# A change to a kernel

A Trainium2 kernel in Tile. Each change is traced through the code before it is run; then its result is given, and at the end why.

## The inputs

From the reference program:

~~~python
D_MODEL = 1024
BATCH = 1
SEQ = 512
DEPTH = 1
D_MIX = D_MODEL
D_NSA = D_MIX // 2
D_CONV = D_MIX - D_NSA
HEAD_DIM = 64
N_HEADS = D_NSA // HEAD_DIM
N_KV = 2
REP = N_HEADS // N_KV
KV_W = N_KV * HEAD_DIM
N_GATES = 3 * N_HEADS
D_IN = D_NSA + 6 * KV_W + N_GATES + 3 * D_CONV
L_CMP = 32
S_CMP = 16
L_SLC = 64
N_SEL = 16
WINDOW = 512
Q_BLOCK = 128
CMP_HIDDEN = 256
CONV_W = 3
D_FF = 2816
N_BUCKETS = 32
MAX_DIST = 128
RMS_EPS = 1e-6
NEG = -1e30
FORCE_BONUS = 1e4
kernel_name = "hybrid_nsa_shortconv_convffn_block"
_drawn_inputs = setup_inputs
def setup_inputs(seed: int = 0) -> dict:
    key = jax.random.key(seed)
    ks = jax.random.split(key, 20)
    def nrm(k, shape, scale):
        return jax.random.normal(k, shape, jnp.float32) * scale
    return {
        'x': nrm(ks[0], (BATCH, SEQ, D_MODEL), 1.0),
        'norm_mix_pre': 1.0 + nrm(ks[1], (DEPTH, D_MODEL), 0.05),
        'norm_mix_post': 1.0 + nrm(ks[2], (DEPTH, D_MODEL), 0.05),
        'norm_ffn_pre': 1.0 + nrm(ks[3], (DEPTH, D_MODEL), 0.05),
        'norm_ffn_post': 1.0 + nrm(ks[4], (DEPTH, D_MODEL), 0.05),
        'w_in': nrm(ks[5], (DEPTH, D_MODEL, D_IN), D_MODEL ** -0.5),
        'pe_cmp_k': nrm(ks[6], (DEPTH, L_CMP, HEAD_DIM), 0.5),
        'pe_cmp_v': nrm(ks[7], (DEPTH, L_CMP, HEAD_DIM), 0.5),
        'w_cmp_k1': nrm(ks[8], (DEPTH, L_CMP * HEAD_DIM, CMP_HIDDEN), (L_CMP * HEAD_DIM) ** -0.5),
        'w_cmp_k2': nrm(ks[9], (DEPTH, CMP_HIDDEN, HEAD_DIM), CMP_HIDDEN ** -0.5),
        'w_cmp_v1': nrm(ks[10], (DEPTH, L_CMP * HEAD_DIM, CMP_HIDDEN), (L_CMP * HEAD_DIM) ** -0.5),
        'w_cmp_v2': nrm(ks[11], (DEPTH, CMP_HIDDEN, HEAD_DIM), CMP_HIDDEN ** -0.5),
        'rel_bias': nrm(ks[12], (N_HEADS, N_BUCKETS), 0.5),
        'conv_mix_w': nrm(ks[13], (DEPTH, CONV_W, D_CONV), CONV_W ** -0.5),
        'w_out': nrm(ks[14], (DEPTH, D_MIX, D_MODEL), D_MIX ** -0.5),
        'w_ffn_up': nrm(ks[15], (DEPTH, D_MODEL, 2 * D_FF), D_MODEL ** -0.5),
        'ffn_conv_w': nrm(ks[16], (DEPTH, CONV_W, 2 * D_FF), CONV_W ** -0.5),
        'w_ffn_down': nrm(ks[17], (DEPTH, D_FF, D_MODEL), D_FF ** -0.5),
    }
def setup_inputs(seed=0):
    import zlib
    import numpy as np
    out = dict(_drawn_inputs(seed))
    spreads = {}
    factors = {'pe_cmp_k': 3.597}
    for name, (base, spread) in spreads.items():
        noise = np.random.default_rng([zlib.crc32(name.encode()), seed]).standard_normal(out[name].shape)
        drawn = base * np.exp(spread * noise) if base else spread * noise
        out[name] = jnp.asarray(drawn.astype(out[name].dtype))
    for name, factor in factors.items():
        out[name] = (out[name] * factor).astype(out[name].dtype)
    return out
~~~

## The kernel

This version passes the check below.

~~~python
import math
from contextlib import ExitStack
from itertools import chain
import numpy as np
import concourse.bass as bass
import concourse.tile as tile
from concourse import mybir
from concourse._compat import with_exitstack
from concourse.masks import make_identity
F32 = mybir.dt.float32
F32R = mybir.dt.float32r
AF = mybir.ActivationFunctionType
ALU = mybir.AluOpType
AX = mybir.AxisListType
S = 512
D = 1024
P = 128
NT = S // P
KT = D // P
HD = 64
NH = 8
NG = 2
NB = 32
NCMP = 31
DFF = 2816
NF = DFF // P
EPS = 1e-6
BIG = 1e30
TRV, OLD, PTAP = 3, 1, ()
CB = lambda m, s, p: s
CS = lambda n, i, g, bs: i > 0 and g == 1 and bs[0] == 0
FEXP, FIN = 1.0, 0.5
NWARM, NB1, PRB = 13, 3, 3
LOADS = "T0 w T1 T2 w T3 T4 T5 w T6 T7", "x0 x1 v x2 x3 s0", "s1"
POOL_LO = {f"c1_{c}" for c in range(0, 8, 2)} | {"v1"}
T_TILES = 20
def f32(ap):
    return ap.bitcast(F32)
class Stream:
    def __init__(self, nc, raw, ring, items, loads=3, splits=2):
        self.nc, self.raw, self.ring, self.items = nc, raw, ring, items
        self.loads, self.splits = loads, splits
        self.raws, self.tiles = [], []
        self.at = 0
        self.pool_lo = set()
        self.other = {}
    def _load(self):
        n = len(self.raws)
        src, cols, name = self.items[n][:3]
        t = self.raw.tile([P, 1024], F32, tag="raw", name=f"raw_{name}")
        self.nc.sync.dma_start(t[:, :cols], src)
        self.raws.append(t)
    def _split(self):
        n = len(self.tiles)
        _, cols, name = self.items[n][:3]
        pool, tag, bufs = self.other.get(name, (self.ring, "ring", None))
        t = pool.tile([P, 2, 1024], F32R, tag=tag, bufs=bufs, name=f"w_{name}")
        self.nc.scalar.activation(t[:, 0, :cols], self.raws[n][:, :cols], AF.Copy)
        eng = self.nc.gpsimd if name in self.pool_lo else self.nc.vector
        eng.tensor_tensor(t[:, 1, :cols], self.raws[n][:, :cols], f32(t[:, 0, :cols]),
                                     op=ALU.subtract)
        self.tiles.append(t)
    def ahead(self, splits, loads):
        last = len(self.items)
        while len(self.tiles) < min(self.at + splits, last):
            while len(self.raws) <= len(self.tiles):
                self._load()
            self._split()
        while len(self.raws) < min(self.at + loads, last):
            self._load()
    def next(self, ahead=None):
        ahead = self.splits if ahead is None else ahead
        self.ahead(1, 1)
        t = self.tiles[self.at]
        self.at += 1
        self.ahead(ahead, ahead + self.loads)
        return t
@with_exitstack
def block_kernel(ctx: ExitStack, tc: tile.TileContext, a, out):
    nc = tc.nc
    MM = nc.tensor.matmul
    act = nc.scalar.activation
    const = ctx.enter_context(tc.tile_pool(name="const", bufs=1))
    rawp = ctx.enter_context(tc.tile_pool(name="rawp", bufs=3))
    ringp = ctx.enter_context(tc.tile_pool(name="ringp", bufs=4))
    hpool = ctx.enter_context(tc.tile_pool(name="hpool", bufs=1))
    ps = ctx.enter_context(tc.tile_pool(name="ps", bufs=1, space=bass.MemoryType.PSUM))
    dram = ctx.enter_context(tc.tile_pool(name="dram", bufs=1, space=bass.MemoryType.DRAM))
    def bank(tag, bufs, name):
        return ps.tile([P, 512], F32, tag=tag, bufs=bufs, name=name)
    mm_bank = lambda name: bank("mm", 3, name)
    sc_bank = lambda name: bank("sc", 2, name)
    pt_bank = lambda name: bank("pt", 2, name)
    o_bank = lambda name: bank("o", 1, name)
    def split(hi, lo, src):
        act(hi, src, AF.Copy)
        nc.vector.tensor_tensor(lo, src, f32(hi), op=ALU.subtract)
    VK = [0, 2, 5, KT]
    items = [(a["w_v"][:, 280 * VK[n]:280 * VK[n + 1]], 280 * (VK[n + 1] - VK[n]), f"v{n}") for n in range(3)]
    wt = lambda n, name: (a["w_t"][n].rearrange("p k c -> p (k c)"), 1024, name)
    c1 = lambda c: (a["w_c1"][c].rearrange("p l c -> p (l c)"), 1024, f"c1_{c}")
    items += [wt(2, "k0"), wt(3, "k1"), wt(4, "q0"), wt(5, "q1"), wt(0, "c0"), wt(1, "c1")]
    items += [c1(0), c1(1), wt(6, "q2"), c1(2), c1(3), wt(7, "q3")] + [c1(c) for c in range(4, 8)]
    items += [wt(n, f"t{n}") for n in range(8, T_TILES)]
    OK = [4, 5, 6, 7, 0, 1, 2, 3]
    items += [(a["w_o"][k * P:(k + 1) * P, :], 1024, f"o{k}") for k in OK]
    UP = [m + h * NF for m in range(NF) for h in range(2)]
    items += [(a["w_u"][m].rearrange("p k c -> p (k c)"), 1024, f"u{m}") for m in UP]
    items += [(a["w_d"][f * P:(f + 1) * P, :], 1024, f"d{f}") for f in range(NF)]
    W = Stream(nc, rawp, ringp, items)
    W.pool_lo |= POOL_LO
    def mm3(dst, wh, wl, xh, xl, first, last):
        MM(dst, wh, xh, start=first, stop=False)
        MM(dst, wh, xl, start=False, stop=False)
        MM(dst, wl, xh, start=False, stop=last)
    opool_cm = tc.tile_pool(name="opool", bufs=2)
    opool = opool_cm.__enter__()
    ph1_cm = tc.tile_pool(name="ph1", bufs=1)
    ph1 = ph1_cm.__enter__()
    def r16(name, dt=F32):
        return ph1.tile([P, 4096], dt, tag="r16", bufs=3, name=name)
    def t2(name):
        return ph1.tile([P, 520], F32, tag="t2", bufs=3, name=name)
    startup = tc.manual_schedule()
    startup.__enter__()
    first = const.tile([P, 1], F32, name="first")
    nc.vector.memset(first, 0.0)
    act(first, first, AF.Exp)
    gT = const.tile([P, KT], F32, name="gT")
    nc.sync.dma_start(gT, a["g_mix_pre"])
    xT = r16("xT").rearrange("p (k s) -> p k s", k=KT)
    xt = r16("xt").rearrange("p (t d) -> p t d", t=NT)
    oh = t2("oh")
    relT = const.tile([NB, NH], F32, name="relT")
    nc.sync.dma_start(oh[:NB, :S], a["onehot"])
    nc.sync.dma_start(relT, a["relT"])
    zero = ph1.tile([P, S], F32R, tag="pth", bufs=2, name="zero")
    nc.vector.memset(f32(zero), 0.0)
    wu = mm_bank("wu")
    for n in range(NWARM):
        MM(wu, zero[:, :P], zero, start=n == 0, stop=n == NWARM - 1)
    vec = t2("vec")
    vbig = ph1.tile([NH, P], F32, tag="gz", bufs=1, name="vbig")
    nc.gpsimd.memset(vbig, BIG)
    vd = dram.tile([NH, 640], F32, name="vd")
    vrows = [dram.tile([P, 4 * 640], F32, name=f"vrows{n}") for n in range(2)]
    def load(what):
        if what == "w":
            W.ahead(0, len(W.raws) + 1)
        elif what == "v":
            nc.sync.dma_start(vd[:, :S], vec[:NH, :S])
            nc.sync.dma_start(vd[:, S:], vbig)
        elif what[0] == "s":
            n = int(what[1])
            nc.sync.dma_start(vrows[n], bass.AP(tensor=vd.tensor, offset=vd.offset + n * 4 * 640,
                                                ap=[[0, P], [1, 4 * 640]]))
        elif what[0] == "T":
            k = int(what[1])
            nc.sync.dma_start(xT[:, k, :], a["xT"][k * P:(k + 1) * P, :])
        else:
            t = int(what[1])
            nc.sync.dma_start(xt[:, t, :], a["x"][t * P:(t + 1) * P, :])
    for what in LOADS[0].split():
        load(what)
    mhalf = const.tile([P, 1], F32, name="mhalf")
    nc.gpsimd.memset(mhalf, -0.5)
    ident = const.tile([P, P], F32, name="ident")
    make_identity(nc, ident)
    zc = [ph1.tile([P, NH, 32], F32, name=f"zc{n}") for n in range(2)]
    bd = ph1.tile([P, 2, 4, P], F32R, name="bd")
    for z in zc:
        nc.gpsimd.memset(z, 0.0)
    nc.gpsimd.memset(f32(bd), 0.0)
    G = const.tile([P, NT, 24], F32, name="G")
    KC = const.tile([P, 2, NG, 32], F32R, name="KC")
    VC = const.tile([P, NG, 2, HD], F32R, name="VC")
    def rstd_of(sa, sb, name):
        r = const.tile([P, 1], F32, tag="rstd", bufs=4, name=name)
        if sb is None:
            nc.gpsimd.tensor_scalar(r, sa, 1.0, EPS, op0=ALU.mult, op1=ALU.add)
        else:
            nc.gpsimd.tensor_scalar(r, sa, sb, EPS, op0=ALU.add, op1=ALU.add)
        nc.gpsimd.tensor_tensor(r, r, mhalf, op=ALU.pow)
        return r
    def stat(name):
        return const.tile([P, 2], F32, tag="stat", bufs=8, name=name)
    hT = hpool.tile([P, 2, KT, S], F32R, name="hT", tag="hT")
    def transposes(t, q, src, name):
        tr = pt_bank(f"tr_{name}_{t}_{q}")
        for k in range(4):
            nc.tensor.transpose(tr[:, k * P:(k + 1) * P],
                                src[:, (4 * q + k) * P:(4 * q + k + 1) * P], ident)
        return tr.rearrange("p (k c) -> p k c", k=4)
    def split_turned(dst, t, q, tr):
        split(dst[:, 0, 4 * q:4 * q + 4, t * P:(t + 1) * P], dst[:, 1, 4 * q:4 * q + 4, t * P:(t + 1) * P], tr)
    def transposed(dst, t, src, name):
        for q in range(2):
            split_turned(dst, t, q, transposes(t, q, src, name))
    V2 = ph1.tile([P, NT, 2, NG, 2, HD], F32R, name="V2")
    R = const.tile([P, 2, NT], F32, name="R")
    Rb = ph1.tile([P, S], F32, name="Rb")
    ones = ph1.tile([P, P], F32, tag="ptl", bufs=2, name="ones")
    nc.gpsimd.memset(ones, 1.0)
    pvs = [o_bank("pv0"), sc_bank("pv1"), sc_bank("pv2"), pt_bank("pv3")]
    wv = []
    for k in range(KT):
        act(hT[:, 0, k, :], xT[:, k, :], AF.Copy, scale=gT[:, k:k + 1])
        nc.vector.scalar_tensor_tensor(hT[:, 1, k, :], xT[:, k, :], gT[:, k:k + 1], f32(hT[:, 0, k, :]),
                                       op0=ALU.mult, op1=ALU.subtract)
        if k == NB1:
            pb = mm_bank("pb")
            MM(pb[:NH, :], relT, oh[:NB, :S], start=True, stop=True)
            act(vec[:NH, :S], pb[:NH, :], AF.Copy, scale=-1.0)
            for what in LOADS[1].split():
                load(what)
        if k == 6:
            W.ahead(1, 1)
        if k in VK:
            wv.append(W.next(0))
        w, kk = wv[-1], k - VK[len(wv) - 1]
        mv = w[:, :, kk * 280:kk * 280 + 280]
        for t in range(NT):
            pv, tok = pvs[t][:, :280], slice(t * P, (t + 1) * P)
            MM(pv, hT[:, 0, k, tok], mv[:, 0], start=k == 0, stop=False)
            MM(pv, hT[:, 1, k, tok], mv[:, 0], start=False, stop=False)
            MM(pv, hT[:, 0, k, tok], mv[:, 1], start=False, stop=k == KT - 1)
    dgs = ph1.tile([P, S], F32, tag="pth", bufs=2, name="dgs")
    for what in LOADS[2].split():
        load(what)
    def square1(t):
        ss = stat(f"ss_{t}")
        act(xt[:, t, :], xt[:, t, :], AF.Square, scale=1.0 / 32.0, accum_out=ss[:, 0:1])
        nc.gpsimd.tensor_scalar(ss[:, 0:1], ss[:, 0:1], 1.0, EPS, op0=ALU.mult, op1=ALU.add)
        nc.gpsimd.tensor_tensor(R[:, 0, t:t + 1], ss[:, 0:1], mhalf, op=ALU.pow)
        nc.vector.tensor_scalar(dgs[:, t * P:(t + 1) * P], ident, R[:, 0, t:t + 1], None, op0=ALU.mult)
    def proj_steps(p, w, k0=0, k1=KT):
        for k in range(k0, k1):
            c = slice(k * P, (k + 1) * P)
            mm3(p, w[:, 0, c], w[:, 1, c], hT[:, 0, k, :], hT[:, 1, k, :], k == 0, k == KT - 1)
            yield
    def proj(name, ahead=None):
        p = mm_bank(f"pp_{name}")
        for _ in proj_steps(p, W.next(ahead)):
            pass
        return p
    W.ahead(2, 3)
    for t in range(NT):
        square1(t)
    W.ahead(3, 3)
    pk = [proj("k0", 0), proj("k1", 0)]
    pq = pt_bank("pp_q0")
    wq = W.next(0)
    W.ahead(1, 2)
    for _ in proj_steps(pq, wq, 0, PRB):
        pass
    prb = mm_bank("prb")
    MM(prb, ones, dgs, start=True, stop=True)
    act(Rb, prb, AF.Copy)
    for _ in proj_steps(pq, wq, PRB, KT):
        pass
    nc.vector.tensor_scalar(R[:, 1], R[:, 0], -1.0, None, op0=ALU.mult)
    U = r16("U").rearrange("p (h u) -> p h u", h=NH)
    for n, v in enumerate(vrows):
        nc.sync.dma_start(U[:, 4 * n:4 * n + 4, :], bass.AP(tensor=v.tensor, offset=v.offset + P - 1,
                                                            ap=[[4 * 640 - 1, P], [640, 4], [1, S]]))
    def v_out(t):
        pv = pvs[t]
        r = R[:, 0, t:t + 1]
        src = pv[:, :256].rearrange("p (b d) -> p b d", d=HD)
        v2 = V2[:, t].rearrange("p b g s d -> p (b g) s d")
        act(v2[:, :, 0, :], src, AF.Copy, scale=r)
        nc.vector.scalar_tensor_tensor(v2[:, :, 1, :], src, r, f32(v2[:, :, 0, :]), op0=ALU.mult, op1=ALU.subtract)
        e = const.tile([P, 24], F32, tag="ge", bufs=2, name=f"ge_{t}")
        act(e, pv[:, 256:280], AF.Exp, scale=R[:, 1, t:t + 1])
        nc.vector.tensor_scalar(e, e, 1.0, None, op0=ALU.add)
        nc.vector.reciprocal(G[:, t, :], e)
    startup.__exit__(None, None, None)
    convw = const.tile([P, 4, 3], F32, name="convw")
    ffnw = const.tile([P, 2 * NF, 3], F32, name="ffnw")
    peT = const.tile([P, 2, 16], F32, name="peT")
    nc.sync.dma_start(peT, a["pe"])
    nc.sync.dma_start(convw, a["conv_w"])
    nc.sync.dma_start(ffnw, a["ffn_w"])
    rmask = const.tile([P, 1], F32, name="rmask")
    nc.gpsimd.memset(rmask, 1.0)
    nc.gpsimd.memset(rmask[:NCMP], 0.0)
    def normed(p, name):
        t = t2(name)[:, :S]
        nc.vector.tensor_tensor(t, p, Rb, op=ALU.mult)
        return t
    KK = r16("KK", F32R).rearrange("p (g s j b c) -> p g s j b c", g=NG, s=2, j=NT, b=2)
    for b in range(2):
        t = normed(pk[b], f"kt{b}")
        for g in range(NG):
            own = slice(g * HD, (g + 1) * HD)
            oth = slice((1 - g) * HD, (2 - g) * HD)
            src = t[own, :].rearrange("p (j c) -> p j c", j=NT)
            split(KK[own, g, 0, :, b, :], KK[own, g, 1, :, b, :], src)
            nc.sync.dma_start(f32(KK[oth, g, :, :, b, :]), f32(KK[own, g, :, :, b, :]))
    for t in range(NT):
        v_out(t)
    Q2 = r16("Q2", F32R).rearrange("p (h t) -> p h t", h=NH)
    def queries(qa, p):
        p = normed(p, f"qt{qa}")
        for e in range(2):
            own = slice(e * HD, (e + 1) * HD)
            oth = slice((1 - e) * HD, (2 - e) * HD)
            h = 2 * qa + e
            act(Q2[own, h, :], p[own, :], AF.Copy, scale=-0.125)
            nc.vector.scalar_tensor_tensor(Q2[oth, h, :], p[own, :], -0.125, f32(Q2[own, h, :]),
                                           op0=ALU.mult, op1=ALU.subtract)
    queries(0, pq)
    queries(1, proj("q1"))
    X = opool.tile([P, 16, 2, 2, NG, 32], F32R, tag="o16", name="X")
    nc.vector.memset(f32(X[:, :, :, :, :, NCMP:]), 0.0)
    def blocks(kv, p):
        p = normed(p, f"ct{kv}")
        for lh in range(2):
            x32 = ph1.tile([P, 8, NG, 32], F32, tag="t2", bufs=3, name=f"x32_{kv}_{lh}")
            for lp in range(2):
                for g in range(NG):
                    src = p[g * HD:(g + 1) * HD, :]
                    v = bass.AP(tensor=src.tensor, offset=src.offset + lp + 16 * lh,
                                ap=[src.ap[0], [2, 8], [16, NCMP]])
                    pev = peT[lp * HD:(lp + 1) * HD, kv, lh * 8:lh * 8 + 8]
                    nc.vector.tensor_tensor(
                        x32[lp * HD:(lp + 1) * HD, :, g, :NCMP], v,
                        pev[:, :, None].to_broadcast([HD, 8, NCMP]), op=ALU.add)
            ls = slice(lh * 8, lh * 8 + 8)
            split(X[:, ls, kv, 0, :, :NCMP], X[:, ls, kv, 1, :, :NCMP], x32[:, :, :, :NCMP])
    phs = {}
    def hidden_steps(c):
        if c == 0:
            phs[0] = mm_bank("ph")
        w = W.next()
        for l in range(2):
            l2 = 2 * c + l
            for kv in range(2):
                xs = X[:, l2, kv].rearrange("p s g n -> p (s g n)")
                for s in range(2):
                    cc = slice(l * 512 + kv * 256, l * 512 + kv * 256 + 256)
                    MM(phs[0][:, kv * 256:kv * 256 + 256], xs, w[:, s, cc],
                       start=l2 == 0 and kv == 0 and s == 0, stop=l2 == 15 and kv == 1 and s == 1)
            yield
    def second_layer():
        w2 = ph1.tile([P, 2, 2, HD], F32, tag="gz", bufs=1, name="w2")
        nc.sync.dma_start(w2, a["w_c2"])
        ph = phs[0]
        g1 = t2("g1")
        act(g1[:HD, :S], ph[HD:, :], AF.Copy)
        nc.vector.tensor_tensor(g1[:HD, :S], ph[:HD, :], g1[:HD, :S], op=ALU.add)
        act(g1[:HD, :S], g1[:HD, :S], AF.Gelu_apprx_tanh)
        pg = pt_bank("pg")
        for n in range(4):
            nc.tensor.transpose(pg[:, n * HD:(n + 1) * HD], g1[:HD, n * P:(n + 1) * P], ident[:HD, :HD])
        GT = ph1.tile([P, 2, HD], F32, tag="t2", bufs=3, name="GT")
        GV = ph1.tile([P, 2, NG, 4, 32], F32, tag="t2", bufs=3, name="GV")
        pgv = pg[:, :256].rearrange("p (v f c) -> p v f c", v=2, f=2)
        nc.vector.tensor_copy(GT, pgv[:, 0])
        for g in range(NG):
            nc.vector.tensor_copy(GV[:, :, g], pgv[:, 1, :, None, 32 * g:32 * g + 32].to_broadcast([P, 2, 4, 32]))
        pc = pt_bank("pc")
        for hf in range(2):
            MM(pc[:HD, :HD], w2[:, hf, 0, :], GT[:, hf, :], start=hf == 0, stop=hf == 1)
        split(KC[:HD, 0], KC[:HD, 1], pc[:HD, :HD].rearrange("p (g n) -> p g n", g=NG))
        nc.sync.dma_start(f32(KC[HD:]), f32(KC[:HD]))
        for g in range(NG):
            pvc = pt_bank(f"pvc{g}")
            for hf in range(2):
                MM(pvc[:, :HD], GV[:, hf, g].rearrange("p r n -> p (r n)"), w2[:, hf, 1, :],
                   start=hf == 0, stop=hf == 1)
            split(VC[:, g, 0, :], VC[:, g, 1, :], pvc[:, :HD])
    def pre_steps():
        for kv in range(2):
            p = mm_bank(f"pp_c{kv}")
            yield from proj_steps(p, W.next())
            blocks(kv, p)
        yield from hidden_steps(0)
        yield from hidden_steps(1)
        for qa in (2, 3):
            p = mm_bank(f"pp_q{qa}")
            yield from proj_steps(p, W.next())
            queries(qa, p)
            if qa == 2:
                yield from hidden_steps(2)
                yield from hidden_steps(3)
        for c in range(4, 8):
            yield from hidden_steps(c)
        second_layer()
        yield
    oTc = opool.tile([P, 2, 4, S], F32R, tag="o16", name="oTc")
    oTn = opool.tile([P, 2, 4, S], F32R, tag="o16", name="oTn")
    def conv_steps():
        for c in range(4):
            pcg = mm_bank(f"pcg{c}")
            yield from proj_steps(pcg, W.next())
            z = t2(f"cz{c}")
            nc.vector.tensor_tensor(z[:, 2:S + 2], pcg, Rb, op=ALU.mult)
            nc.gpsimd.memset(z[:, :2], 0.0)
            pxt = mm_bank(f"pxt{c}")
            yield from proj_steps(pxt, W.next())
            nc.vector.tensor_tensor(z[:, 2:S + 2], pxt, z[:, 2:S + 2], op=ALU.mult)
            nc.gpsimd.tensor_tensor(z[:, 2:S + 2], z[:, 2:S + 2], Rb, op=ALU.mult)
            t = t2(f"ct{c}")
            nc.gpsimd.tensor_scalar(t[:, :S], z[:, 2:S + 2], convw[:, c, 2:3], 1.0, op0=ALU.mult, op1=ALU.mult)
            for tap in (1, 0):
                (nc.gpsimd if tap in PTAP else nc.vector).scalar_tensor_tensor(t[:, :S], z[:, tap:S + tap], convw[:, c, tap:tap + 1], t[:, :S],
                                               op0=ALU.mult, op1=ALU.add)
            nc.gpsimd.tensor_tensor(t[:, :S], t[:, :S], Rb, op=ALU.mult)
            pbg = mm_bank(f"pbg{c}")
            yield from proj_steps(pbg, W.next())
            nc.vector.tensor_tensor(t[:, :S], pbg, t[:, :S], op=ALU.mult)
            split(oTc[:, 0, c, :], oTc[:, 1, c, :], t[:, :S])
    filler = chain(pre_steps(), conv_steps())
    def fill(n):
        for _ in range(n):
            next(filler, None)
    zs = {}
    pcs = {}
    def compressed_scores(i, h0, h1):
        if i not in pcs:
            pcs[i] = CB(mm_bank, sc_bank, pt_bank)(f"pcs{i}")
        pcv = pcs[i].rearrange("p (h s n) -> p h s n", h=NH, s=2)
        for h in range(h0, h1):
            MM(pcv[:, h], Q2[:, h, i * P:(i + 1) * P], KC[:, :, h // 4, :],
               start=True, stop=True)
    def compressed_softmax(i):
        nv = 8 * i + 7
        z = zs[i] = zc[i % 2]
        if i < 2:
            nc.gpsimd.memset(z[:, :, nv:], 0.0)
        pcv = pcs[i].rearrange("p (h s n) -> p h s n", h=NH, s=2)
        zv = z[:, :, :nv]
        u0 = 384 - P * i + 31
        uv = U[:, :, u0:u0 + 16 * (nv - 1) + 1:16]
        nc.vector.tensor_tensor(zv, pcv[:, :, 0, :nv], uv, op=ALU.add)
        nc.vector.tensor_tensor(zv, pcv[:, :, 1, :nv], zv, op=ALU.add)
        m = const.tile([P, NH], F32, tag="cm", bufs=2, name=f"cm{i}")
        nc.vector.tensor_reduce(m, zv, axis=AX.X, op=ALU.min)
        nc.vector.tensor_tensor(zv, zv, m[:, :, None].to_broadcast([P, NH, nv]), op=ALU.subtract)
        act(zv, zv, AF.Exp, scale=-1.0)
        sm = const.tile([P, NH], F32, tag="csm", bufs=2, name=f"csm{i}")
        nc.vector.tensor_reduce(sm, zv, axis=AX.X, op=ALU.add)
        nc.vector.reciprocal(sm, sm)
        gv = G[:, i, :].rearrange("p (h b) -> p h b", b=3)[:, :, 0]
        nc.vector.tensor_tensor(sm, sm, gv, op=ALU.mult)
        if i == 0:
            nc.vector.tensor_scalar(sm, sm, rmask, None, op0=ALU.mult)
        nc.vector.tensor_tensor(zv, zv, sm[:, :, None].to_broadcast([P, NH, nv]), op=ALU.mult)
    class Part:
        def __init__(self, i, g, bs):
            self.i, self.g, self.bs, self.n = i, g, bs, f"{i}{g}{bs[0]}"
            self.p, self.nk = {}, P * (i + 1)
            nb = len(bs)
            self.sums = const.tile([P, 4, nb], F32, tag=f"sums{nb}", bufs=2, name=f"sums{self.n}")
            self.mins = const.tile([P, 4, nb], F32, tag=f"mins{nb}", bufs=2, name=f"mins{self.n}")
        def score(self, r):
            i, g, nk = self.i, self.g, self.nk
            h = 4 * g + r
            q = Q2[:, h, i * P:(i + 1) * P]
            sc = sc_bank(f"sc{self.n}{r}")
            p = self.p[r] = ph1.tile([P, S], F32, tag="P", bufs=8, name=f"P{self.n}{r}")
            n = nk * len(self.bs)
            for s in range(2):
                k = KK[:, g, s, :i + 1, self.bs[0], :] if i else KK[:, g, s, 0].rearrange("p b c -> p (b c)")
                MM(sc[:, :n], q, k, start=s == 0, stop=s == 1)
            for b in range(len(self.bs)):
                v = p[:, b * nk:(b + 1) * nk]
                m = self.mins[:, r, b:b + 1]
                nc.vector.tensor_tensor_reduce(v, sc[:, b * nk:(b + 1) * nk], U[:, h, 384 - P * i:S], 1.0, 3e38,
                                               ALU.add, ALU.min, m)
                act(v, v, AF.Exp, bias=m, scale=-1.0, accum_out=self.sums[:, r, b:b + 1])
        def scale(self, r0=0, r1=4):
            i, g, nk, bs = self.i, self.g, self.nk, self.bs
            sums = self.sums[:, r0:r1]
            nc.vector.reciprocal(sums, sums)
            gv = G[:, i, 12 * g:12 * g + 12].rearrange("p (r b) -> p r b", b=3)
            nc.vector.tensor_tensor(sums, sums, gv[:, r0:r1, 1 + bs[0]:2 + bs[-1]], op=ALU.mult)
            for r in range(r0, r1):
                for b in range(len(bs)):
                    v = self.p[r][:, b * nk:(b + 1) * nk]
                    nc.gpsimd.tensor_scalar(v, v, self.sums[:, r, b:b + 1], 1.0, op0=ALU.mult, op1=ALU.mult)
        def chunks(self):
            return [(b, j) for b in range(len(self.bs)) for j in range(self.i + 1)]
        def turn(self, b, j):
            tr = pt_bank(f"tr{self.n}{b}{j}")
            c0 = b * self.nk + j * P
            for r in range(4):
                nc.tensor.transpose(tr[:, r * P:(r + 1) * P], self.p[r][:, c0:c0 + P], ident)
            pth = ph1.tile([P, S], F32R, tag="pth", bufs=2, name=f"pth{self.n}{b}{j}")
            ptl = ph1.tile([P, S], F32R, tag="ptl", bufs=2, name=f"ptl{self.n}{b}{j}")
            split(pth, ptl, tr)
            return pth, ptl
        def pv(self, o, b, j, pt, first, last):
            v = V2[:, j, self.bs[b], self.g].rearrange("p s d -> p (s d)")
            MM(o, v, pt[0], start=first, stop=False)
            MM(o, v, pt[1], start=False, stop=last)
    def compressed_turn(i, g):
        tr = pt_bank(f"trc{i}{g}")
        nc.tensor.transpose(tr[:, :P], zs[i][:, 4 * g:4 * g + 4, :].rearrange("p r n -> p (r n)"), ident)
        zt = ph1.tile([P, 2, P], F32R, tag="gz", bufs=1, name=f"zt{i}{g}")
        split(zt[:, 0, :], zt[:, 1, :], tr[:, :P])
        for r in range(4):
            rows = slice(32 * r, 32 * r + 32)
            nc.sync.dma_start(f32(bd[rows, :, r, :]), f32(zt[rows]))
    def compressed_pv(o, g):
        vc = VC[:, g].rearrange("p s d -> p (s d)")
        for s in range(2):
            MM(o, vc, bd[:, s].rearrange("p r c -> p (r c)"), start=False, stop=s == 1)
    def finish(o, i, g):
        tok = slice(i * P, (i + 1) * P)
        t = t2(f"olo{i}{g}")
        act(t[:HD, :S], o[HD:, :], AF.Copy)
        ov = o[:HD, :].rearrange("p (k e c) -> p k e c", e=2, c=P)
        tv = t[:HD, :S].rearrange("p (k e c) -> p k e c", e=2, c=P)
        f = ph1.tile([P, 2, P], F32, tag="gz", bufs=1, name=f"fin{i}{g}")
        for e in range(2):
            nc.vector.tensor_tensor(f[e * HD:(e + 1) * HD], ov[:, :, e, :], tv[:, :, e, :], op=ALU.add)
        split(oTn[:, 0, 2 * g:2 * g + 2, tok], oTn[:, 1, 2 * g:2 * g + 2, tok], f)
    parts = []
    for i in range(NT - 1, -1, -1):
        for g in range(NG):
            parts += [(i, g, (0, 1))] if i == 0 else [(i, g, (0,)), (i, g, (1,))]
    nsteps = len(parts)
    PRE1, PRE2 = 8 * 4 + 2 * 4, 8 + 1
    cur = Part(*parts[0])
    for r in range(4):
        cur.score(r)
        if r % 2:
            cur.scale(r - 1, r + 1)
    o = None
    done = 0
    for n, (i, g, bs) in enumerate(parts):
        nxt = Part(*parts[n + 1]) if n + 1 < nsteps else None
        first, last = bs[0] == 0, bs[-1] == 1
        if n < 2:
            want = (PRE1, PRE1 + PRE2)[n]
        else:
            want = PRE1 + PRE2 + int(96 * ((n - 1) / (nsteps - 2)) ** FEXP)
        inner = int((want - done) * FIN) if n != 1 else 0
        fill(want - done - inner)
        done = want
        if n == 1:
            compressed_scores(i, 0, NH)
            compressed_softmax(i)
        if first:
            o = o_bank(f"o{i}{g}")
        if OLD and last and g == 1 and i:
            compressed_scores(i - 1, 0, NH)
            compressed_softmax(i - 1)
        todo = cur.chunks()
        pend = None
        for m in range(max(4, len(todo))):
            if nxt and m < 4:
                nxt.score(m)
                if not OLD and CS(n, i, g, bs):
                    compressed_scores(i - 1, 2 * m, 2 * m + 2)
                    if m == 3:
                        compressed_softmax(i - 1)
                if m % 2:
                    nxt.scale(m - 1, m + 1)
            if m < len(todo):
                pt = cur.turn(*todo[m])
                if m == 0 and (first if n > 1 else last):
                    compressed_turn(i, g)
            else:
                pt = None
            fill(inner * (m + 1) // 4 - inner * m // 4 if m < 4 else 0)
            if pend:
                cur.pv(o, *pend[0], pend[1], first and pend[0] == todo[0], False)
            pend = (todo[m], pt) if pt else None
        if pend:
            cur.pv(o, *pend[0], pend[1], first and pend[0] == todo[0], False)
        if last:
            compressed_pv(o, g)
            finish(o, i, g)
        cur = nxt
    fill(1000)
    ph1_cm.__exit__(None, None, None)
    late = ctx.enter_context(tc.tile_pool(name="late", bufs=1, reuse_waits="tile", side="right"))
    x1 = late.tile([P, NT, D], F32, name="x1")
    h2T = hpool.tile([P, 2, KT, S], F32R, tag="hT", name="h2T")
    LAST_O, LAST = 4, 3
    def token_major(w_tiles, ys, acts, on_half, on_tile, order):
        for t in range(NT):
            for hf in range(2):
                for w, k in zip(w_tiles, order):
                    one(ys[t, hf], acts, w, k, t, hf, False, k == order[-1])
                on_half(t, hf)
            on_tile(t)
    def one(y, acts, w, k, t, hf, first, last):
        oh_, ol_ = acts(k, t)
        cs = slice(hf * 512, (hf + 1) * 512)
        MM(y, oh_, w[:, 0, cs], start=first, stop=False)
        MM(y, ol_, w[:, 0, cs], start=False, stop=False)
        MM(y, oh_, w[:, 1, cs], start=False, stop=last)
    with tc.tile_pool(name="ph2", bufs=1, reuse_waits="tile") as ph2:
        g1t = ph2.tile([P, D], F32, name="g1t")
        g2t = ph2.tile([P, D], F32, name="g2t")
        nc.sync.dma_start(g1t, a["g_mix_post"].broadcast_to([P, D]))
        nc.sync.dma_start(g2t, a["g_ffn_pre"].broadcast_to([P, D]))
        nc.sync.dma_start(x1, a["x"].rearrange("(t p) d -> p t d", p=P))
        for k in OK[-LAST_O:]:
            W.other[f"o{k}"] = (ph2, "wl", LAST_O)
        def oacts(k, t):
            o_ = oTn if k < 4 else oTc
            tok = slice(t * P, (t + 1) * P)
            return o_[:, 0, k % 4, tok], o_[:, 1, k % 4, tok]
        banks = {(0, 0): pt_bank, (0, 1): pt_bank, (1, 0): mm_bank, (1, 1): mm_bank,
                 (2, 0): mm_bank, (2, 1): o_bank, (3, 0): sc_bank, (3, 1): sc_bank}
        sweep = [(1, 0), (1, 1), (2, 0), (3, 0), (3, 1), (0, 0), (0, 1), (2, 1)]
        ys = {th: banks[th](f"y{th[0]}{th[1]}") for th in sweep}
        for n, k in enumerate(OK[:-LAST_O]):
            w = W.next()
            for th in sweep:
                one(ys[th], oacts, w, k, *th, n == 0, False)
        ssq, tts = {}, {}
        def half_done(t, hf):
            if hf == 0:
                ssq[t] = stat(f"ssy{t}")
                tts[t] = ph2.tile([P, D], F32, tag="tt", bufs=3, name=f"tt{t}")
            cs = slice(hf * 512, (hf + 1) * 512)
            junk = ph2.tile([P, S], F32, tag="junk", bufs=2, name=f"jk{t}{hf}")
            act(junk, ys[t, hf], AF.Square, scale=1.0 / 32.0, accum_out=ssq[t][:, hf:hf + 1])
            nc.vector.tensor_tensor(tts[t][:, cs], ys[t, hf], g1t[:, cs], op=ALU.mult)
            if TRV == 0 and hf == 0 and t >= 2:
                transposed(h2T, t - 2, tts[t - 2], "h2")
            if TRV == 1 and hf == 1 and t in (1, 2):
                transposed(h2T, t - 1, tts[t - 1], "h2")
            if TRV == 2 and hf == 0 and t in (2, 3):
                transposed(h2T, t - 2, tts[t - 2], "h2")
        def tile_done(t):
            r = rstd_of(ssq[t][:, 0:1], ssq[t][:, 1:2], f"rsy{t}")
            s2 = stat(f"ss2_{t}")
            for hf in range(2):
                cs = slice(hf * 512, (hf + 1) * 512)
                nc.vector.scalar_tensor_tensor(x1[:, t, cs], tts[t][:, cs], r, x1[:, t, cs],
                                               op0=ALU.mult, op1=ALU.add)
                act(tts[t][:, cs], x1[:, t, cs], AF.Square, scale=1.0 / 32.0, accum_out=s2[:, hf:hf + 1])
            if TRV == 3 and t in (1, 2):
                transposed(h2T, t - 1, tts[t - 1], "h2")
            r = rstd_of(s2[:, 0:1], s2[:, 1:2], f"rs2_{t}")
            nc.vector.scalar_tensor_tensor(tts[t], x1[:, t, :], r, g2t, op0=ALU.mult, op1=ALU.mult)
        W.ahead(LAST_O + 2, LAST_O + 3)
        wl = [W.next(2) for _ in range(LAST_O)]
        token_major(wl, ys, oacts, half_done, tile_done, OK[-LAST_O:])
        def up_mm(pu, w, cols):
            for k in range(KT):
                c = slice(k * P, (k + 1) * P)
                mm3(pu[:, cols], w[:, 0, c], w[:, 1, c], h2T[:, 0, k, cols], h2T[:, 1, k, cols],
                    k == 0, k == KT - 1)
        early = []
        W.ahead(3, 6)
        for n in range(3):
            w = W.next(3 - n)
            pu = mm_bank(f"pu{n}")
            up_mm(pu, w, slice(0, 256))
            early.append((w, pu))
            if n:
                transposed(h2T, n + 1, tts[n + 1], "h2")
        for w, pu in early:
            up_mm(pu, w, slice(256, 512))
    opool_cm.__exit__(None, None, None)
    ph3 = ctx.enter_context(tc.tile_pool(name="ph3", bufs=1, reuse_waits="tile"))
    aT = ph3.tile([P, NF, 2, S], F32R, name="aT")
    def cv(name):
        return ph3.tile([P, S], F32, tag="cv", bufs=6, name=name)
    def up_conv(m, pu):
        t = cv(f"cv{m}")
        act(t, pu, AF.Copy, scale=ffnw[:, m, 2:3])
        nc.vector.scalar_tensor_tensor(t[:, 1:], pu[:, :S - 1], ffnw[:, m, 1:2], t[:, 1:], op0=ALU.mult, op1=ALU.add)
        nc.vector.scalar_tensor_tensor(t[:, 2:], pu[:, :S - 2], ffnw[:, m, 0:1], t[:, 2:], op0=ALU.mult, op1=ALU.add)
        return t
    ts = {}
    for n, m in enumerate(UP):
        if n < len(early):
            pu = early[n][1]
        else:
            w = W.next()
            pu = mm_bank(f"pu{n}")
            up_mm(pu, w, slice(0, S))
        ts[m] = up_conv(m, pu)
        if m >= NF:
            f = m - NF
            tg, tu = ts[f], ts[m]
            act(tg, tg, AF.Gelu_apprx_tanh)
            nc.vector.tensor_tensor(tg, tg, tu, op=ALU.mult)
            split(aT[:, f, 0, :], aT[:, f, 1, :], tg)
    def dacts(f, t):
        tok = slice(t * P, (t + 1) * P)
        return aT[:, f, 0, tok], aT[:, f, 1, tok]
    banks = {(0, 0): pt_bank, (0, 1): pt_bank, (1, 0): o_bank, (1, 1): sc_bank,
             (2, 0): sc_bank, (2, 1): mm_bank, (3, 0): mm_bank, (3, 1): mm_bank}
    ys = {th: banks[th](f"z{th[0]}{th[1]}") for th in banks}
    for f in range(NF - LAST):
        w = W.next()
        for th in banks:
            one(ys[th], dacts, w, f, *th, f == 0, False)
    gpo = ph3.tile([P, D], F32, name="gpo")
    nc.sync.dma_start(gpo, a["g_ffn_post"].broadcast_to([P, D]))
    fin = {}
    def half_done(t, hf):
        if hf == 0:
            fin[t] = stat(f"ssz{t}")
        junk, tt = cv(f"jz{t}{hf}"), cv(f"tz{t}{hf}")
        act(junk, ys[t, hf], AF.Square, scale=1.0 / 32.0, accum_out=fin[t][:, hf:hf + 1])
        nc.vector.tensor_tensor(tt, ys[t, hf], gpo[:, hf * 512:(hf + 1) * 512], op=ALU.mult)
        fin[t, hf] = tt
    def tile_done(t):
        r = rstd_of(fin[t][:, 0:1], fin[t][:, 1:2], f"rsz{t}")
        for hf in range(2):
            cs = slice(hf * 512, (hf + 1) * 512)
            nc.vector.scalar_tensor_tensor(fin[t, hf], fin[t, hf], r, x1[:, t, cs], op0=ALU.mult, op1=ALU.add)
            nc.sync.dma_start(out[t * P:(t + 1) * P, cs], fin[t, hf])
    wl = [W.next(1) for _ in range(LAST)]
    token_major(wl, ys, dacts, half_done, tile_done, list(range(NF - LAST, NF)))
def _bucket_onehot():
    d = np.arange(S)
    df = np.maximum(d, 1).astype(np.float32)
    large = 16 + (np.log(df / np.float32(16)) / np.float32(math.log(8.0)) * np.float32(16)).astype(np.int32)
    bucket = np.where(d < 16, d, np.minimum(large, NB - 1))
    m = np.zeros((NB, S), np.float32)
    m[bucket, S - 1 - d] = 1.0
    return m
def _layout(i):
    w = i["w_in"][0]
    def cols(c0, n=P):
        return w[:, c0:c0 + n].reshape(KT, P, n).transpose(1, 0, 2)
    order = [512, 640, 768, 1024] + [P * q for q in range(4)]
    for c in range(4):
        order += [1816 + P * c, 2328 + P * c, 1304 + P * c]
    w_v = np.concatenate([cols(896), cols(1152, 152)], axis=2).reshape(P, KT * 280)
    c1 = np.stack([i["w_cmp_k1"][0].reshape(16, P, 256), i["w_cmp_v1"][0].reshape(16, P, 256)], axis=2)
    c2 = np.stack([i["w_cmp_k2"][0].reshape(2, P, HD), i["w_cmp_v2"][0].reshape(2, P, HD)], axis=2)
    pe = np.stack([i["pe_cmp_k"][0].reshape(16, P).T, i["pe_cmp_v"][0].reshape(16, P).T], axis=1)
    arrays = {
        "x": i["x"][0],
        "xT": i["x"][0].T,
        "g_mix_pre": i["norm_mix_pre"][0].reshape(KT, P).T, "g_mix_post": i["norm_mix_post"],
        "g_ffn_pre": i["norm_ffn_pre"], "g_ffn_post": i["norm_ffn_post"],
        "w_t": np.stack([cols(c) for c in order]),
        "w_v": w_v,
        "w_c1": c1.reshape(8, 2, P, 512).transpose(0, 2, 1, 3),
        "w_c2": c2.transpose(1, 0, 2, 3),
        "pe": pe,
        "relT": i["rel_bias"].T,
        "onehot": _bucket_onehot(),
        "conv_w": i["conv_mix_w"][0].reshape(3, 4, P).transpose(2, 1, 0),
        "ffn_w": i["ffn_conv_w"][0].reshape(3, 2 * NF, P).transpose(2, 1, 0),
        "w_o": i["w_out"][0],
        "w_u": i["w_ffn_up"][0].reshape(KT, P, 2 * NF, P).transpose(2, 1, 0, 3),
        "w_d": i["w_ffn_down"][0],
    }
    return {k: np.ascontiguousarray(v) for k, v in arrays.items()}
def kernel(**inputs):
    import concourse.bacc as bacc
    from concourse.bass_utils import run_bass_kernel_spmd
    arrays = _layout({k: np.asarray(v) for k, v in inputs.items()})
    nc = bacc.Bacc("TRN2", target_bir_lowering=False, num_devices=1)
    a = {k: nc.dram_tensor(f"in_{k}", v.shape, mybir.dt.from_np(v.dtype), kind="ExternalInput").ap()
         for k, v in arrays.items()}
    out = nc.dram_tensor("out_0", (S, D), F32, kind="ExternalOutput").ap()
    with tile.TileContext(nc) as tc:
        block_kernel(tc, a, out)
    r = run_bass_kernel_spmd(nc, [{f"in_{k}": v for k, v in arrays.items()}], core_ids=[0])
    return r.results[0]["out_0"].reshape(1, S, D)
~~~

## The check

Each version is built for the chip and then run in the instruction-level simulator with its race detector on. The run must end, and the outputs must be finite and agree with the reference within bounds. A version can fail by a data race, a semaphore race, a deadlock, NaN or inf, wrong values, a read of memory that it has not written, or a refusal by the build. The simulator fills memory that was never written with NaN and refuses most reads of bytes that still belong to an earlier tile. Tile gives a tile its slot at its first write; tiles of one tag take their slots in the order in which the code first writes them, while other ready work may be reordered; a deadlock over slots is found when the kernel is built.

## Change 1, to the kernel above

~~~diff
--- before.py
+++ after.py
@@ -30,7 +30,7 @@
 CB = lambda m, s, p: s
 CS = lambda n, i, g, bs: i > 0 and g == 1 and bs[0] == 0
 FEXP, FIN = 1.0, 0.5
-NWARM, NB1, PRB = 13, 3, 3
+NWARM, NB1, NB2, PRB = 13, 1, 3, 3
 LOADS = "T0 w T1 T2 w T3 T4 T5 w T6 T7", "x0 x1 v x2 x3 s0", "s1"
 POOL_LO = {f"c1_{c}" for c in range(0, 8, 2)} | {"v1"}
 T_TILES = 20
@@ -99,8 +99,8 @@
     items = [(a["w_v"][:, 280 * VK[n]:280 * VK[n + 1]], 280 * (VK[n + 1] - VK[n]), f"v{n}") for n in range(3)]
     wt = lambda n, name: (a["w_t"][n].rearrange("p k c -> p (k c)"), 1024, name)
     c1 = lambda c: (a["w_c1"][c].rearrange("p l c -> p (l c)"), 1024, f"c1_{c}")
-    items += [wt(2, "k0"), wt(3, "k1"), wt(4, "q0"), wt(5, "q1"), wt(0, "c0"), wt(1, "c1")]
-    items += [c1(0), c1(1), wt(6, "q2"), c1(2), c1(3), wt(7, "q3")] + [c1(c) for c in range(4, 8)]
+    items += [wt(2, "k0"), wt(3, "k1"), wt(0, "c0"), wt(4, "q0"), wt(5, "q1"), wt(1, "c1")]
+    items += [wt(6, "q2"), c1(0), c1(1), c1(2), c1(3), wt(7, "q3")] + [c1(c) for c in range(4, 8)]
     items += [wt(n, f"t{n}") for n in range(8, T_TILES)]
     OK = [4, 5, 6, 7, 0, 1, 2, 3]
     items += [(a["w_o"][k * P:(k + 1) * P, :], 1024, f"o{k}") for k in OK]
@@ -210,6 +210,7 @@
         if k == NB1:
             pb = mm_bank("pb")
             MM(pb[:NH, :], relT, oh[:NB, :S], start=True, stop=True)
+        if k == NB2:
             act(vec[:NH, :S], pb[:NH, :], AF.Copy, scale=-1.0)
             for what in LOADS[1].split():
                 load(what)
@@ -248,15 +249,15 @@
         square1(t)
     W.ahead(3, 3)
     pk = [proj("k0", 0), proj("k1", 0)]
-    pq = pt_bank("pp_q0")
+    pc0 = pt_bank("pp_c0")
     wq = W.next(0)
     W.ahead(1, 2)
-    for _ in proj_steps(pq, wq, 0, PRB):
+    for _ in proj_steps(pc0, wq, 0, PRB):
         pass
     prb = mm_bank("prb")
     MM(prb, ones, dgs, start=True, stop=True)
     act(Rb, prb, AF.Copy)
-    for _ in proj_steps(pq, wq, PRB, KT):
+    for _ in proj_steps(pc0, wq, PRB, KT):
         pass
     nc.vector.tensor_scalar(R[:, 1], R[:, 0], -1.0, None, op0=ALU.mult)
     U = r16("U").rearrange("p (h u) -> p h u", h=NH)
@@ -309,8 +310,6 @@
             act(Q2[own, h, :], p[own, :], AF.Copy, scale=-0.125)
             nc.vector.scalar_tensor_tensor(Q2[oth, h, :], p[own, :], -0.125, f32(Q2[own, h, :]),
                                            op0=ALU.mult, op1=ALU.subtract)
-    queries(0, pq)
-    queries(1, proj("q1"))
     X = opool.tile([P, 16, 2, 2, NG, 32], F32R, tag="o16", name="X")
     nc.vector.memset(f32(X[:, :, :, :, :, NCMP:]), 0.0)
     def blocks(kv, p):
@@ -328,6 +327,9 @@
                         pev[:, :, None].to_broadcast([HD, 8, NCMP]), op=ALU.add)
             ls = slice(lh * 8, lh * 8 + 8)
             split(X[:, ls, kv, 0, :, :NCMP], X[:, ls, kv, 1, :, :NCMP], x32[:, :, :, :NCMP])
+    blocks(0, pc0)
+    for qa in range(2):
+        queries(qa, proj(f"q{qa}"))
     phs = {}
     def hidden_steps(c):
         if c == 0:
@@ -371,19 +373,16 @@
                    start=hf == 0, stop=hf == 1)
             split(VC[:, g, 0, :], VC[:, g, 1, :], pvc[:, :HD])
     def pre_steps():
-        for kv in range(2):
-            p = mm_bank(f"pp_c{kv}")
-            yield from proj_steps(p, W.next())
-            blocks(kv, p)
-        yield from hidden_steps(0)
-        yield from hidden_steps(1)
+        p = mm_bank("pp_c1")
+        yield from proj_steps(p, W.next())
+        blocks(1, p)
         for qa in (2, 3):
             p = mm_bank(f"pp_q{qa}")
             yield from proj_steps(p, W.next())
             queries(qa, p)
             if qa == 2:
-                yield from hidden_steps(2)
-                yield from hidden_steps(3)
+                for c in range(4):
+                    yield from hidden_steps(c)
         for c in range(4, 8):
             yield from hidden_steps(c)
         second_layer()
@@ -522,7 +521,7 @@
         for g in range(NG):
             parts += [(i, g, (0, 1))] if i == 0 else [(i, g, (0,)), (i, g, (1,))]
     nsteps = len(parts)
-    PRE1, PRE2 = 8 * 4 + 2 * 4, 8 + 1
+    PRE1, PRE2 = 8 * 3 + 2 * 4, 8 + 1
     cur = Part(*parts[0])
     for r in range(4):
         cur.score(r)
~~~

### Trace

1. The hunks, in order.
 - Constants: `NB1` goes 3→1, and `NB2 = 3` is new.
 - `items`: c0 moves ahead of q0, and c1 ahead of q2. Hidden-layer weights c1_0 and c1_1 move behind q2. This touches tags "raw" (3) and "ring" (4).
 - k loop: `pb` (tag "mm", 3 banks) is filled at k=1 and evacuated to `vec` at k=3.
 - Startup: the third projection goes into `pc0`, a "pt" bank, instead of `pq`.
 - The early `queries(0, pq)` and `queries(1, ...)` are removed.
 - After the body of `blocks`: `blocks(0, pc0)`, then `queries(qa, proj(f"q{qa}"))` for two trips ("t2", "mm", X, Q2).
 - `pre_steps`: only c1 remains of the c pair, and all of hidden 0 to 3 follows q2.
 - `PRE1`: 40→32.

2. `NB1`/`NB2`. Is `pb` filled before its operands exist, or read before it is filled? `oh` and `relT` are loaded by DMAs issued before the loop, and Tile tracks the matmul's reads. The matmul at k=1 precedes `act(vec[:NH, :S], pb[:NH, :], ...)` at k=3, and a tracked dependency joins the two engines. `load` for "v" still follows the `vec` write, and s0 follows "v". `pb` is assigned at trip 1 and used at trip 3 of the same function, so the name is bound. Its bank is held two trips longer, yet the next "mm" user is `pp_k0`, after the loop. Mm rotation: wu 0, pb 1, k0 2, k1 0, prb 1. `prb` waits on the `vec` copy, which is earlier in the ACT order. Closed.

3. Stream order. Which weights does each consumer take?
 - `W.next` calls run v0, v1, v2, k0, k1, `wq`, proj q0, proj q1, `pre_steps` c1, q2, hidden 0 to 3, q3, hidden 4 to 7.
 - Items run v0..v2, k0, k1, c0, q0, q1, c1, q2, c1_0..c1_3, q3, c1_4..c1_7, t8.
 - They match one for one. `wt(0)` is column 512, as before for c0; `wt(1)` is 640, `wt(4)` is 0, `wt(5)` is 128.
 - `hidden_steps(c)` must meet chunk c1_c: c=0 is the 11th item after v2, counting k0 3, k1 4, c0 5, q0 6, q1 7, c1 8, q2 9, c1_0 10 in zero-based index, and the call order gives index 10 as well.
 - `POOL_LO` goes by name, so the same chunks are subtracted on GpSimd in SBUF. The name "c1" itself is not in the set.

4. Ring slots. Could four slots stall? By tile index: k0 takes slot 3, k1 slot 0 (after v0), c0 slot 1 (after v1), q0 slot 2 (after v2). `W.ahead(1, 2)` splits q0 in startup, after the v matmuls in PE order. From then on, a `next()` with its default argument holds the current tile plus two ahead, three of four. Raw tiles are first written in index order and freed by their own splits. There is no circular wait.

5. `pc0`. Is the "pt" bank safe? `pvs[3]` takes the first "pt" bank and `pp_c0` the second. All eight k steps go to `pc0`: 0 to 2 before `prb`, 3 to 7 after. `start` is set at k==0 only, and `prb` is in an "mm" bank, so its start flag leaves the other group's bits alone; the Trainium skill's PSUM page says that the clear covers only the output's own bank. The sole reader is `normed(p, "ct0")` on VectorE, with one PSUM input plus `Rb` in SBUF, which is legal. Later turns wait for that read.

6. `blocks(0, pc0)` in its new place. What does it read?
 - `Rb` is written in startup. `peT` is loaded by `nc.sync.dma_start(peT, a["pe"])`, earlier in the code. X's column 31 is set by the memset just above.
 - The call sits after the `def`, and `split` and `normed` are defined earlier.
 - x32 columns :31 are written for both lp halves and both g, over 8 l values, and only `:NCMP` is read. Last index: lp 1 + 16·1 + 2·7 + 16·30 = 511, inside the row.

7. "t2" has three slots. Order: oh, vec, kt0, kt1, ct0, x32_00, x32_01, qt0, qt1. Within `blocks`, ct0 and the two x32 tiles are live: three, exactly the pool. ct0 takes vec's slot after the DMA of `vec`. x32_00 needs kt0 finished, x32_01 needs kt1 finished, and both are consumed by the KK splits issued earlier. Freeing ct0 does need a later tile, x32_01, but x32_01's own slot waits for kt1 and not for ct0, so nothing waits in a circle.

8. Q2 and scores. Does part 0 read unwritten heads? `queries(0)` and `queries(1)` write heads 0 to 3, own and opposite halves. `cur.score(r)` for (3, 0, (0,)) uses heads 0 to 3, and comes later. "mm" banks for q0 and q1: slots 1 and 2, freed by `act(Rb, prb)` and by `normed` of kt0. Q2's "r16" slot is that of `xt` (order xT, xt, U, KK, Q2), whose last readers are the `square1` squares in startup.

9. Filler count. Yields: c1 8, q2 8, hidden 0 to 3 8, q3 8, which is 32 = `PRE1`; then hidden 4 to 7 8 and one after `second_layer()`, 9 = `PRE2`.
 - At n=0, 16 steps run first and 16 as inner. Code after a projection's last yield runs on the next step: `blocks(1, p)` at step 9, `queries(2, p)` at step 17, before hidden 0.
 - n=0 scores (3, 0, (1,)): heads 0 to 3 only.
 - At n=1 `inner` is 0, so `fill(9)` runs `queries(3)`, the hidden steps, and `second_layer()` on step 41, since the 40th stops at a hidden yield.
 - Only then come `compressed_scores(3, 0, NH)`, needing all of Q2 and KC, and the scores of heads 4 to 7.
 - Both are met by step 41, KC on exactly that step. From n=2 `want` starts at 41 and adds up to 96, the 12 conv projections of 8.

10. Accumulation in `ph`. X for kv=0 is complete from `blocks(0)` and for kv=1 from `blocks(1)`, before hidden 0. The single `start` at l2==0, kv==0, s==0 clears the bank; kv=1 lands on disjoint columns with clear bits and overwrites. `ph` stays open across q3, which uses another "mm" bank: two remain to rotate. `ph` is read in `second_layer` after l2=15.

11. Tags "gz" (vbig, w2, zt, fin) and "o16" (X, then oTn at `finish` of n=1, then oTc) keep their first-write order. `pq` has no remaining reader, and local `pc` in `second_layer` is a different name from `pc0`.

12. Weighing. No step yields a fault. The riskiest access is `compressed_scores` at n=1, which reads KC on an exact yield count. The line `PRE1, PRE2 = 8 * 3 + 2 * 4, 8 + 1` closes it, as 41 steps run `second_layer()`. The forecast is a pass, with residual doubt about scheduling around the three fully used "t2" slots.

Verdict before the run: it passes the check (chance of passing: 93 in 100).

### Result

The version passed the check.

## Why change 1 passed

A near version read memory that it had not written, or went out of bounds:

~~~text
RuntimeError: Attempt to read data for sbuf tensor KC_141 (id: 24) accessed memory that's uninitialized
~~~

From that version to this one:

~~~diff
--- before.py
+++ after.py
@@ -522,5 +522,5 @@
             parts += [(i, g, (0, 1))] if i == 0 else [(i, g, (0,)), (i, g, (1,))]
     nsteps = len(parts)
-    PRE1, PRE2 = 8 * 3 + 4, 4 + 1
+    PRE1, PRE2 = 8 * 3 + 2 * 4, 8 + 1
     cur = Part(*parts[0])
     for r in range(4):
~~~

The most fragile place is the hand-counted filler. `compressed_scores(i, 0, NH)` at n == 1 reads `KC`, and `KC` is written only in `second_layer()`, which runs inside `pre_steps`. That generator now yields 8 for c1, 8 for q2, 8 for hidden chunks 0 to 3, 8 for q3, 8 for chunks 4 to 7, and 1 after `second_layer()`: 41.

`PRE1, PRE2 = 8 * 3 + 2 * 4, 8 + 1` asks for 32 at n == 0 and 9 more at n == 1, exactly 41. The 41st `next` runs `second_layer()` before the scores are written in code order, so Tile has a write on which to make the reads depend.

The near version differs only in `8 * 3 + 4, 4 + 1`: 28 plus 5, or 33 steps. The 33rd step runs `queries(3, ...)` and the first half of chunk 4; `second_layer()` is still 8 steps off. The compressed matmuls are then traced with no earlier write of `KC`, and the message names `KC_141` as uninitialized.

The deciding rule comes from the code (each `hidden_steps` call yields twice) and the message: a read traced ahead of its only write has nothing to wait for.

On a chip. No chip run of this version is shown, and a pass in the simulator leaves that open.

The trace in hindsight. The forecast was right, by the right cause. Step 9 decided it: it counted 32 and 9 yields and placed `second_layer()` on step 41, ahead of `compressed_scores`. The near version's 33 steps confirm that this count is what guards `KC`.

Step 1 is wrong to say that c1 moves ahead of q2: c1 already stood ahead of q2 and keeps zero-based index 8 in both lists. Step 3 has one false phrase: "c=0 is the 11th item after v2". Chunk c1_0 has zero-based index 10, so it is the 11th item of the whole list and the 8th after v2. Its conclusion stands, since the call order also gives index 10.

Step 12's doubt about the three "t2" slots is settled: the kernel built and ran to the end.

To carry over. When a change moves work into or out of a generator that is drained by hand-counted steps, recount its yields and check that the step holding each producer is drained before the first traced read of its result.
